# A change to a kernel

A Trainium2 kernel in raw Bass. Each change is traced through the code before it is run; then its result is given, and at the end why.

## The inputs

From the reference program:

~~~python
D_MODEL = 1024
BATCH = 1
SEQ = 256
DEPTH = 1
GDN_HEADS = 4
GDN_DK = 128
GDN_DV = 128
ML_HEADS = 4
ML_DK = 128
ML_DV = 128
CONV_WIDTH = 4
CHUNK = 64
GATE_SOFTCAP = 15.0
N_EXPERTS = 32
TOP_K = 4
D_EXPERT = 1024
SWIGLU_LIMIT = 7.0
SWIGLU_ALPHA = 1.702
EXPERT_BLOCK = 256
NORM_EPS = 1e-6
GDN_QK = GDN_HEADS * GDN_DK
GDN_V = GDN_HEADS * GDN_DV
ML_QK = ML_HEADS * ML_DK
ML_V = ML_HEADS * ML_DV
IN_WIDTHS = (GDN_QK, GDN_QK, GDN_V, GDN_V, GDN_HEADS, GDN_HEADS,
             ML_QK, ML_QK, ML_V, ML_V, ML_HEADS, ML_HEADS,
             D_MODEL, D_MODEL)
D_IN = sum(IN_WIDTHS)
SPLIT_POINTS = [int(s) for s in np.cumsum(IN_WIDTHS)[:-1]]
kernel_name = "hybrid_gdn_mlstm_moe_block"
~~~

The reference program's inputs, by name, type and shape:

~~~text
x: float32 [1, 256, 1024]
norm_mix: float32 [1, 1024]
w_in: float32 [1, 1024, 6160]
gdn_conv: float32 [1, 4, 1536]
gdn_a_log: float32 [1, 4]
gdn_dt_bias: float32 [1, 4]
gdn_norm: float32 [1, 128]
ml_conv: float32 [1, 4, 1024]
ml_b_i: float32 [1, 4]
ml_b_f: float32 [1, 4]
ml_norm: float32 [1, 512]
w_up_gdn: float32 [1, 512, 1024]
w_up_ml: float32 [1, 512, 1024]
w_out: float32 [1, 1024, 1024]
norm_ffn: float32 [1, 1024]
w_router: float32 [1, 1024, 32]
b_router: float32 [1, 32]
w_gate_up: float32 [1, 32, 1024, 2048]
b_gate_up: float32 [1, 32, 2048]
w_down: float32 [1, 32, 1024, 1024]
b_down: float32 [1, 32, 1024]
norm_final: float32 [1024]
~~~

## The kernel

This version passes the check below. Parts that the changes do not touch are left out, as marked.

~~~python
from contextlib import ExitStack
import concourse.bass as bass
from concourse import mybir
F32 = mybir.dt.float32
I32 = mybir.dt.int32
U32 = mybir.dt.uint32
BF16 = mybir.dt.bfloat16
ALU = mybir.AluOpType
ACT = mybir.ActivationFunctionType
AX = mybir.AxisListType
P = 128
GATE_SOFTCAP = 15.0
# ... lines 13 to 16 left out
HALF = 512
SLOTS = 64
RING = 8
DOUBLES = 10
MIXER_PLACES = 4
PIECE = 2048
TAPS = 4
def decoder_layer(nc, x, norm_mix, w_in, gdn_conv, gdn_a_log, gdn_dt_bias, gdn_norm, ml_conv,
                  ml_b_i, ml_b_f, ml_norm, w_up_gdn, w_up_ml, w_out, norm_ffn, w_router,
                  b_router, w_gate_up, b_gate_up, w_down, b_down, norm_final, out):
    _, S, D = x.shape
    E = w_router.shape[2]
    FE = w_down.shape[2]
    H = gdn_a_log.shape[1]
    DH = gdn_norm.shape[1]
    T = S // P
    KC = D // P
    HC = H * DH // P
# ... lines 35 to 56 left out
    PW = PIECE // KC
# ... lines 58 to 62 left out
    OUT_FIRST = UP_FIRST + 4
    MOE_FIRST = OUT_FIRST + 4
    GU, DN = 0, 1
    doubles, released = [], []
    def weights_of(g):
        return GROUPS[g][:1] if g == SHARED else GROUPS[g]
    def fetch_down(g):
        doubles.extend((DN, col, side) for side in range(2) for col in weights_of(g))
    for g in range(N_GROUPS):
        a, b = GROUPS[g]
        doubles.extend((GU, a, i) for i in range(KC // 2))
        if g != SHARED:
            released.extend((GU, a, i) for i in range(KC // 2))
        if g > 0:
            fetch_down(g - 1)
            released.extend((DN, col, side) for side in range(2) for col in weights_of(g - 1))
        if g != SHARED:
            doubles.extend((GU, b, i) for i in range(KC // 2))
# ... lines 81 to 83 left out
    doubles.extend((GU, LONE, i) for i in range(KC // 2))
    released.extend((GU, LONE, i) for i in range(KC // 2))
    fetch_down(N_GROUPS - 1)
    released.extend((DN, col, side) for side in range(2) for col in weights_of(N_GROUPS - 1))
    doubles.extend((DN, LONE, side) for side in range(2))
    released.extend((DN, LONE, side) for side in range(2))
    release_of = {d: i for i, d in enumerate(released)}
    assert len(set(doubles)) == len(release_of) == 6 * E
    with ExitStack() as ctx:
        def sb(name, shape, dt=F32):
            return ctx.enter_context(nc.sbuf_tensor(name, shape, dt))
        sems = {}
        def sem(name):
            if name not in sems:
                sems[name] = ctx.enter_context(nc.semaphore(name))
            return sems[name]
        ring = sb("ring", [P, DOUBLES, 2 * PIECE])
# ... lines 101 to 104 left out
        def mixer_only(n):
            at_early[0] += n
            assert at_early[0] <= 2 * PIECE
# ... lines 108 to 110 left out
        xs = sb("xs", [P, T, D])
        hn = sb("hn", [P, T, D])
# ... lines 113 to 130 left out
        om = hn[:, 0, :].rearrange("p (t c) -> p t c", t=T)
        og = hn[:, 1, :].rearrange("p (t c) -> p t c", t=T)
        scal_rows = ltm[0:4 * H, 0, :, :].rearrange("p t i -> p (t i)")
        scr = cvm[:, 2 * HC - 2:2 * HC, :].rearrange("p a s -> p (a s)")
        ident = sb("ident", [P, P])
# ... lines 136 to 148 left out
        fnorm = sb("fnorm", [P, D])
# ... lines 150 to 168 left out
        ss = sb("ss", [P, 2 * H])
        rstd = sb("rstd", [P, 2 * H])
# ... lines 171 to 190 left out
        picked = sb("picked", [3 * E, 2, SLOTS], BF16)
        load8 = sb("load8", [P, E])
        top8 = sb("top8", [P, 8])
        top8i = sb("top8i", [P, 8], U32)
        heavy = sb("heavy", [P, 1])
        shift27 = sb("shift27", [P, 1])
        of_last = sb("of_last", [P, T])
        at_heavy = sb("at_heavy", [P, E])
        moved = sb("moved", [P, T, E])
        of_heavy = sb("of_heavy", [P, T])
        ids = sb("ids", [1, XCOLS], I32)
        ecol = sb("ecol", [P, 1])
        rankT = cvm[0:E, 2 * HC - 2, :]
        eq = dead_k[:, S:S + T * TOP_K * E].rearrange("p (t j e) -> p t j e", t=T, j=TOP_K)
        at_prm = [0]
        def by_expert(n):
            at_prm[0] += n
            return prm[0:E, at_prm[0] - n:at_prm[0]]
        again, order, cntc, heavy_col = by_expert(MORE), by_expert(MORE), by_expert(1), by_expert(1)
# ... lines 210 to 219 stand in the diff
        xT = cvg[:, 0:4, :].rearrange("p a (b s) -> p (a b) s", b=2)
        act = cvg[:, 4:8, :].rearrange("p (e a) s -> p e (a s)", e=2)
        actT = cvg[:, 8:12, :].rearrange("p (e a) s -> p e (a s)", e=2)
        glu_g = cvm[:, 0:2, :].rearrange("p a s -> p (a s)")
        glu_u = cvm[:, 2:4, :].rearrange("p a s -> p (a s)")
        glu_s = cvm[:, 4:6, :].rearrange("p a s -> p (a s)")
        scat_left = onehot
        actT_left = act[:, 1, :]
        ysb = vb[:, :, :, :].rearrange("p h t i -> p (h t i)")
        bdn = ysb[0:E, :]
        logitsT = dead_k[0:E, 0:S]
        x2T = cvg[:, 0:KC, :]
        def landed(eng, j):
# ... lines 233 to 247 stand in the diff
        def here(eng, d):
            name, before = full(place_at[d])
            eng.wait_ge(sem(name), 16 * (before + turn_at[d] + 1))
        def done_with(eng, d):
            eng.wait_ge(sem("double_done"), release_of[d] + 1)
        def gate_up_done(eng, g, e):
            if g == SHARED and e == 0:
                eng.wait_ge(sem("shared_first_done"), 1)
            else:
                done_with(eng, (GU, LONE if g == N_GROUPS else weights_of(g)[min(e, len(weights_of(g)) - 1)], KC // 2 - 1))
        def down_done(eng, g):
            done_with(eng, (DN, weights_of(g)[-1], 1))
        def left_count(eng):
            return eng.value_load(n_left[0:1, 0:1], min_val=0, max_val=EXTRA)
        w_in_v = w_in.rearrange("l (k p) c -> p (l k) c", p=P)
        up_v = [w.rearrange("l (k p) c -> p (l k) c", p=P) for w in (w_up_ml, w_up_gdn)]
        out_v = w_out.rearrange("l (k p) c -> p (l k) c", p=P)
        gu_v = w_gate_up.rearrange("l e (i p j) c -> (l e) p i (j c)", p=P, j=2)
        dn_v = w_down.rearrange("l e (m p j) c -> (l e) p m (j c)", p=P, j=4)
        def by_block(place, k):
            return place.rearrange("p (k c) -> p k c", k=k)
        def slot3(s, k):
            return by_block(ring[:, s // 2, (s % 2) * PIECE:(s % 2 + 1) * PIECE], k)
        block = ctx.enter_context(nc.Block())
        @block.sync
        def _(sp):
            for t in range(T):
                sp.dma_start(xs[:, t, :], x.rearrange("b (t p) d -> p (b t) d", p=P)[:, t, :]).then_inc(sem(f"x{t}_loaded"), 16)
            at = 0
            for src, name in ((gdn_conv, "l w (c p) -> (l w c) p"), (ml_conv, "l w (c p) -> (l w c) p"),
                              (norm_mix, "l (c p) -> (l c) p"), (norm_ffn, "l (c p) -> (l c) p")):
                v = src.rearrange(name, p=P)
                sp.dma_start(prm[at:at + v.shape[0], :], v).then_inc(sem("prm_loaded"), 16)
                at += v.shape[0]
            for dst, src in ((sbias[:, 0:H], gdn_dt_bias), (sbias[:, 2 * H:3 * H], ml_b_i), (sbias[:, 3 * H:4 * H], ml_b_f),
                            (alog[:, :], gdn_a_log)):
                sp.dma_start(dst, src.rearrange("l c -> (l c)").partition_broadcast(P)).then_inc(sem("sbias_loaded"), 16)
            def put(s, src, k):
                sp.dma_start(slot3(s, k), src).then_inc(sem(f"w_full{s}"), 16)
            def fetch(i, e):
                kind, col, part = doubles[i]
                src = (gu_v, dn_v)[kind][bass.ds(e, 1), :, part, :].rearrange("e p c -> p e c")
                sp.dma_start(by_block(double(doubles[i]), 1), src).then_inc(sem(full(place_at[doubles[i]])[0]), 16)
            def fixed(col):
                return STAND_IN + 1 + col
            for j in range(MOE_FIRST):
                if j >= RING:
                    sp.wait_ge(sem("piece_done"), j - RING + 1)
                if j < N_IN:
                    put(j % RING, w_in_v[:, :, in_cols[j]:in_cols[j] + PW], KC)
                elif j < OUT_FIRST:
                    i = j - UP_FIRST
                    put(j % RING, up_v[i // 2][:, :, (i % 2) * HALF:(i % 2 + 1) * HALF], HC)
                else:
                    i = j - OUT_FIRST
                    put(j % RING, out_v[:, 2 * i:2 * i + 2, :], 2)
                if j == RING:
                    fetch(0, fixed(0))
            for i in range(1, DOUBLES):
                s = ring_order[i]
                if s == 5:
                    sp.wait_ge(sem("piece_done"), N_IN - 1)
                elif s == 8:
                    sp.wait_ge(sem("piece_done"), N_IN)
                elif s == 9:
                    sp.wait_ge(sem("piece_done"), MOE_FIRST)
                elif s in (6, 7):
                    sp.wait_ge(sem("og_ready"), T)
                else:
                    sp.wait_ge(sem("piece_done"), UP_FIRST + 2 * s + 2)
# ... lines 318 to 324 stand in the diff
                        sp.wait_ge(sem("items_ready"), 1)
# ... lines 326 to 331 stand in the diff
                    one = sp.value_load(ids[0:1, bass.ds(LEFT + n, 1)], min_val=0, max_val=E - 1)
                    sp.wait_ge(sem("sums_done"), n * T + T)
                    for i in range(6):
                        src = gu_v[bass.ds(one, 1), :, i, :] if i < 4 else dn_v[bass.ds(one, 1), :, i - 4, :]
                        sp.dma_start(by_block(ring[:, i, :], 1),
                                     src.rearrange("e p c -> p e c")).then_inc(sem(full(i)[0]), 16)
            for t in range(T):
                sp.wait_ge(sem("result_ready"), t + 1)
                sp.dma_start(out.rearrange("b (t p) d -> p (b t) d", p=P)[:, t, :], hn[:, t, :]).then_inc(sem("stored"), 16)
            sp.wait_ge(sem("stored"), 16 * T)
        @block.gpsimd
        def _(pool):
            n = [0]
            def link(ins):
                n[0] += 1
                ins.then_inc(sem("pool_step"), 1)
                pool.wait_ge(sem("pool_step"), n[0])
            link(pool.memset(ident[:, :], 0.0))
            pool.affine_select(out=ident[:, :], in_=ident[:, :], compare_op=ALU.not_equal, fill=1.0, base=0,
                               pattern=[[-1, P]], channel_multiplier=1).then_inc(sem("ident_ready"), 1)
# ... lines 352 to 382 left out
            for i in range(3):
                own = slice(i * E, (i + 1) * E)
# ... lines 385 to 391 left out
        assert MOE_FIRST % RING == 0
        @block.tensor
        def _(pe):
            def proj(j):
# ... lines 396 to 401 left out
                w = slot3(j % RING, KC)
# ... lines 403 to 410 left out
            def transposes(src, banks, signal):
                for i, s in enumerate(src):
                    mm = pe.transpose(B[banks[i // 4]][:, (i % 4) * P:(i % 4 + 1) * P], s, ident[:, :])
                    if i % 4 == 3 or i == len(src) - 1:
# ... lines 415 to 429 left out
            def keep_busy(n, at=7):
                for i in range(n):
                    pe.matmul(B[at][:, 0:P], ident[:, :], ident[:, :], start=True, stop=True)
            keep_busy(12)
            pe.wait_ge(sem("prm_loaded"), 64)
            pe.transpose(B[4][:, 0:96], prm[:, :], ident[0:96, 0:96]).then_inc(sem("prm_turned"), 1)
            keep_busy(8)
            for t in range(T):
                pe.wait_ge(sem("hn_ready"), t + 1)
                transposes([hn[:, t, k * P:(k + 1) * P] for k in range(KC)], [2 * t, 2 * t + 1], "h_turned")
# ... lines 440 to 445 left out
            for t in range(T):
                mm = pe.transpose(B[5][:, t * 4 * H:(t + 1) * 4 * H], scal_rows[:, t * P:(t + 1) * P], ident[0:4 * H, 0:4 * H])
# ... lines 448 to 453 left out
            pe.matmul(B[5][:, 64 + 2 * H:64 + 4 * H], triu[:, :], g8[:, 1, :], start=True, stop=False,
                      skip_group_check=True)
            pe.matmul(B[5][:, 64 + 3 * H:64 + 4 * H], ones[:, :], g8[:, 0, H:2 * H], start=False, stop=True,
                      skip_group_check=True)
            pe.matmul(B[5][:, 96:96 + H], ones[:, :], g8[:, 0, 0:H], start=True, stop=True,
                      skip_group_check=True).then_inc(sem("cum_done"), 1)
            proj(2)
            pe.wait_ge(sem("row_source_ready"), 1)
            for t in range(T):
                pe.transpose(B[5][0:2 * H, 128 + t * P:128 + (t + 1) * P], rowsrc[:, t, :], ident[:, :])
            for t in range(T):
                mm = pe.transpose(B[4][0:H, 128 + t * P:128 + (t + 1) * P], acol[:, t, :], ident[:, :])
# ... lines 466 to 473 left out
            for t in range(T):
                mm = pe.transpose(B[5][:, 480 + t * H:480 + (t + 1) * H], cmrow[:, t * P:(t + 1) * P], ident[0:H, 0:H])
            mm.then_inc(sem("runmax_turned"), 1)
            def spread(src, first, banks, signal):
                n = src.shape[0]
                for h in range(H):
                    mm = pe.matmul(B[banks[h // 2]][:, (h % 2) * S:(h % 2 + 1) * S],
                                   ident[0:n, first + h:first + h + 1].to_broadcast([n, P]), src[:, :],
# ... lines 482 to 508 left out
            def level_t1(m):
                pe.wait_ge(sem("level_ready"), m + 1)
                per_head((0, 1), "t1_done",
                         lambda h, t: (ltm[:, h, t, :], ident[:, :] if m == 0 else inv[:, h, t, :]))
# ... lines 513 to 581 left out
            def lift(i):
# ... lines 583 to 588 left out
                src = cvm[:, 0:HC, :]
                w = slot3(j % RING, HC)
                for c in range(4):
                    for k in range(HC):
                        mm = pe.matmul(B[6 + c // 2][:, (c % 2) * S:(c % 2 + 1) * S], w[:, k, c * P:(c + 1) * P],
                                       src[:, k, :], start=(k == 0), stop=(k == HC - 1))
                mm.then_inc(sem("piece_done"), 1)
            def lift_chunk(i, t, banks):
                landed(pe, UP_FIRST + 2 + i)
                w = slot3((UP_FIRST + 2 + i) % RING, HC)
                for c in range(4):
                    for k in range(HC):
                        at = (c % 2) * S + t * P
                        mm = pe.matmul(B[banks[c // 2]][:, at:at + P], w[:, k, c * P:(c + 1) * P],
# ... lines 603 to 626 left out
            def out_product(i, k, t, n):
                kk = 2 * i + k
                return pe.matmul(B[2 * t + n], gate_g[:, kk, t * P:(t + 1) * P],
                                 slot3((OUT_FIRST + i) % RING, 2)[:, k, n * HALF:(n + 1) * HALF],
# ... lines 631 to 645 left out
            for t in range(T):
                pe.wait_ge(sem("x2_ready"), t + 1)
                transposes([xs[:, t, k * P:(k + 1) * P] for k in range(KC)], [4 + 2 * t, 5 + 2 * t], "x2_turned")
# ... lines 649 to 656 left out
            for t in range(T):
                mm = pe.transpose(B[1][:, t * E:(t + 1) * E], logitsT[:, t * P:(t + 1) * P], ident[0:E, 0:E])
            mm.then_inc(sem("logits_done"), 1)
            def gather(n, b):
                for k in range(KC // 2 * b, KC // 2 * (b + 1)):
                    for t in range(T):
                        by_row = hn[:, t, :].rearrange("s (i p j) -> s i j p", p=P, j=2)
# ... lines 664 to 666 left out
            def open_gate_up(n, e):
# ... lines 668 to 670 left out
                for half in range(2):
                    for side in range(2):
                        at = side * FE + half * HALF
                        pe.matmul(B[4 + half][side * SLOTS:(side + 1) * SLOTS, :], picked[:, e, :], bgu[:, at:at + HALF],
                                  start=True, stop=False, skip_group_check=True)
            def gate_up_row(k, e, w, after=None):
                for half in range(2):
                    for side in range(2):
                        at = side * FE + half * HALF
                        mm = pe.matmul(B[4 + half][side * SLOTS:(side + 1) * SLOTS, :], xT[:, k, e * SLOTS:(e + 1) * SLOTS],
                                       w[:, (k % 2) * PIECE + at:(k % 2) * PIECE + at + HALF], start=False,
                                       stop=(k == KC - 1), skip_group_check=True)
                return mm
            def gate_up(n, e):
# ... lines 685 to 687 left out
                    pe.wait_ge(sem("xT_ready"), n * 2 + 2)
                elif e == 1:
                    pe.wait_ge(sem("xT_ready"), 2)
                if e == 1:
                    open_gate_up(n, 1)
                for i in range(KC // 2):
                    if n == 0 and e == 0 and i % 2 == 0:
                        pe.wait_ge(sem("xT_ready"), i // 2 + 1)
                    d = (GU, col, i)
                    here(pe, d)
                    for k in (2 * i, 2 * i + 1):
                        mm = gate_up_row(k, e, double(d))
                    if not keeps:
                        mm.then_inc(sem("double_done"), 1)
                    elif i == KC // 2 - 1:
                        mm.then_inc(sem("shared_first_done"), 1)
            def down(n, sides=(0, 1)):
                if sides[0] == 0:
                    pe.wait_ge(sem("turned_copied"), n * 2 + 2)
# ... lines 707 to 715 stand in the diff
                                mm = pe.matmul(B[6 + half][e * SLOTS:(e + 1) * SLOTS, :], actT[:, e, at:at + SLOTS],
                                               by_block(double(of[e]), 4)[:, j, half * HALF:(half + 1) * HALF],
                                               start=(side == 0 and j == 0), stop=(side == 1 and j == 3),
# ... lines 719 to 726 stand in the diff
                                       by_block(w, 4)[:, j, half * HALF:(half + 1) * HALF],
                                       start=(side == 0 and j == 0), stop=(side == 1 and j == 3),
                                       skip_group_check=True)
                return mm
            def turn_act(n, e, to):
                pe.wait_ge(sem("act_ready"), n * 2 + (e + 1))
                by_row = act[:, e, :].rearrange("s (p j) -> s j p", j=4)
                for c in range(4):
                    mm = pe.transpose(B[to][:, c * P:(c + 1) * P], by_row[:, c, :], ident[:, :])
                mm.then_inc(sem("act_turned"), 1)
            def turn_weighted(n, to):
                pe.wait_ge(sem("weighted_ready"), n * (2 * T) + 2 * T)
                for t in range(T):
                    mm = pe.transpose(B[to][:, t * P:(t + 1) * P], weighted[:, t, :], ident[:, :])
                mm.then_inc(sem("weighted_turned"), 1)
            def scatter(n):
                pe.wait_ge(sem("y_copied"), n * 2 + 2)
                pe.wait_ge(sem("scat_ready"), n + 1)
                for t in range(T):
                    for half in range(2):
                        mm = pe.matmul(B[2 * t + half], scat[:, t, :], ysb[:, half * HALF:(half + 1) * HALF],
                                       start=False, stop=False, skip_group_check=True)
                mm.then_inc(sem("scattered"), 1)
            def seed_sums():
# ... lines 751 to 753 left out
                for t in range(T):
                    for half in range(2):
                        pe.matmul(B[2 * t + half], gatesT[:, t * P:(t + 1) * P], bdn[:, half * HALF:(half + 1) * HALF],
                                  start=True, stop=False, skip_group_check=True)
# ... lines 758 to 760 left out
            at = T * E
            pe.matmul(B[1][:, at:at + E], striu[:, :], chosen[:, 0, :], start=True, stop=True)
            pe.matmul(B[1][:, at + E:at + 2 * E], striu[:, :], chosen[:, 1, :], start=True, stop=False)
            pe.matmul(B[1][:, at + E:at + 2 * E], ones[:, :], chosen[:, 0, :], start=False,
# ... lines 765 to 771 left out
            for t in range(T):
                pe.transpose(B[0][0:E, t * P:(t + 1) * P], gates[:, t, :], ident[:, :])
            for t in range(T):
                pe.transpose(B[1][0:E, t * P:(t + 1) * P], lg[:, t, :], ident[:, :])
# ... lines 776 to 779 left out
            mm.then_inc(sem("counts_done"), 1)
            gate_up(0, 0)
            pe.wait_ge(sem("again_ready"), 1)
            pe.matmul(B[0][0:E, S + 8:S + 8 + MORE], striu[0:E, 0:E], again[:, :], start=True, stop=True)
            pe.matmul(B[0][:, S + 16:S + 16 + MORE], ones[0:E, :], again[:, :], start=True, stop=True).then_inc(sem("order_done"), 1)
            pe.wait_ge(sem("onehot_ready"), 4 * T)
            gather(1, 1)
            gather(1, 0)
            gate_up(0, 1)
            pe.wait_ge(sem("placed_ready"), 1)
            for t in range(T):
                pe.matmul(B[0][:, 32 + t * EXTRA:32 + (t + 1) * EXTRA], gatesT[:, t * P:(t + 1) * P], placed[:, :],
                          start=True, stop=True)
            for t in range(T):
                pe.matmul(B[0][:, 64 + t * EXTRA:64 + (t + 1) * EXTRA], rankT[:, t * P:(t + 1) * P], placed[:, :],
                          start=True, stop=False)
                pe.matmul(B[0][:, 64 + t * EXTRA:64 + (t + 1) * EXTRA], ones[0:E, :], shift[:, :], start=False, stop=True)
            pe.matmul(B[0][:, 96:96 + EXTRA], ecol[0:E, :].to_broadcast([E, P]), placed[:, :], start=True,
                      stop=True).then_inc(sem("extra_done"), 1)
            turn_act(0, 0, 2)
# ... lines 800 to 810 stand in the diff
                turn_act(n, 0, 6)
                scatter(n - 1)
                pe.wait_ge(sem("onehot_ready"), n * (2 * T) + 4 * T)
                gather(n + 1, 1)
                pe.wait_ge(sem("turned_copied"), n * 2 + 1)
                gather(n + 1, 0)
                pe.wait_ge(sem("xT_ready"), n * 2 + 3)
                turn_act(n, 1, 7)
                pe.wait_ge(sem("xT_ready"), n * 2 + 4)
                turn_weighted(n, 6)
                open_gate_up(n + 1, 0)
            last = N_GROUPS - 1
            gate_up(N_GROUPS, 0)
            pe.wait_ge(sem("scat_ready"), N_GROUPS)
            down(last, (0,))
            turn_act(N_GROUPS, 0, 4)
            turn_weighted(N_GROUPS, 5)
            pe.wait_ge(sem("turned_copied"), N_GROUPS * 2 + 1)
            pe.wait_ge(sem("scat_ready"), N_GROUPS + 1)
            keep_busy(8, 4)
            down(last, (1,))
            def scatter_lone():
                for t in range(T):
                    for half in range(2):
                        own = slice(half * SLOTS, (half + 1) * SLOTS)
                        mm = pe.matmul(B[2 * t + half], scat_left[own, t, :], ysb[own, half * HALF:(half + 1) * HALF],
                                       start=False, stop=True, skip_group_check=True)
# ... lines 838 to 845 stand in the diff
            for mm in scatter_lone():
                mm.then_inc(sem("sums_done"), 1)
            left = left_count(pe)
            with pe.If(left > 0):
                with pe.Fori(0, left) as n:
                    pe.wait_ge(sem("picked_ready"), n + ROUNDS * 2 + 1)
                    for k in range(KC):
                        for t in range(T):
                            by_row = hn[:, t, :].rearrange("s (i p j) -> s i j p", p=P, j=2)
                            pe.matmul(B[6 + k // 4][:, (k % 4) * P:(k % 4 + 1) * P], by_row[:, k // 2, k % 2, :],
                                      onehot[:, t, :], start=(t == 0), stop=(t == T - 1))
                    for t in range(T):
                        mm = pe.transpose(B[5][:, t * P:(t + 1) * P], weighted[:, t, :], ident[:, :])
                    mm.then_inc(sem("weighted_turned"), 1)
                    pe.wait_ge(sem("scat_ready"), n + ROUNDS + 1)
                    for half in range(2):
                        for side in range(2):
                            at = side * FE + half * HALF
                            pe.matmul(B[4 + half][side * SLOTS:(side + 1) * SLOTS, :], picked[:, 0, :], bgu[:, at:at + HALF],
                                      start=True, stop=False, skip_group_check=True)
# ... lines 866 to 869 left out
                    mm.then_inc(sem("double_done"), 1)
                    pe.wait_ge(sem("act_ready"), n + ITEMS + 1)
                    by_row = act[:, 0, :].rearrange("s (p j) -> s j p", j=4)
                    for c in range(4):
                        mm = pe.transpose(B[6][:, c * P:(c + 1) * P], by_row[:, c, :], ident[:, :])
                    mm.then_inc(sem("act_turned"), 1)
                    pe.wait_ge(sem("turned_copied"), n + ITEMS + 1)
                    for side in range(2):
                        left_here(pe, 4 + side, n)
                        mm = down_lone(side, ring[:, 4 + side, :])
                    mm.then_inc(sem("double_done"), 1)
                    pe.wait_ge(sem("y_copied"), n * 2 + ROUNDS * 2 + 2)
                    for mm in scatter_lone():
                        mm.then_inc(sem("sums_done"), 1)
        @block.vector
        def _(dve):
# ... lines 886 to 894 left out
            dve.memset(rstd[:, :], 1.0).then_inc(sem("root_warm"), 1)
            link(dve.memset(sbias[:, H:2 * H], 0.0))
            def mean_square(norm, t):
                dve.wait_ge(sem("x_squared"), norm * T + t + 1)
                dve.tensor_scalar(ss[:, t:t + 1], ss[:, t:t + 1], 1.0 / D, NORM_EPS, ALU.mult,
                                  ALU.add).then_inc(sem("mean_square_ready"), 1)
            def normalised(norm, t, done):
                dve.wait_ge(sem("root_ready"), norm * T + t + 1)
                link(dve.reciprocal(rstd[:, t:t + 1], rstd[:, t:t + 1]))
                dve.tensor_scalar(hn[:, t, :], xs[:, t, :], rstd[:, t:t + 1], None, ALU.mult).then_inc(sem(done), 1)
# ... lines 905 to 928 left out
            def conv(j):
                for c in range(2):
# ... lines 931 to 933 left out
                    elif i < 4 * HC:
# ... lines 935 to 937 left out
                    src = B[6 + j % 2][:, c * S:(c + 1) * S]
                    if c == 0:
                        dve.wait_ge(sem("conv_tap3"), 2 * j + 2)
                    for tap in (2, 1, 0):
                        d = TAPS - 1 - tap
                        w = prmT[:, col + tap * stride:col + tap * stride + 1]
                        ins = dve.scalar_tensor_tensor(out=dst[:, d:], in0=src[:, 0:S - d], scalar=w, in1=dst[:, d:],
# ... lines 945 to 997 left out
            for h in range(H):
                src = B[4 + h // 2][:, (h % 2) * S:(h % 2 + 1) * S]
                link(dve.tensor_scalar(pt[:, h, 0:2, :].rearrange("p b i -> p (b i)"), src, acol[:, 0, h:h + 1], 0.0,
                                       ALU.subtract, ALU.max))
                ins = dve.tensor_scalar(pt[:, h, 2, :], src[:, P:S], acol[:, 1, h:h + 1], 0.0, ALU.subtract, ALU.max)
# ... lines 1003 to 1030 left out
            ib = bc(ident[:, :].unsqueeze(1), [P, H * T, P])
# ... lines 1032 to 1046 left out
            def level_dve(m, between=None):
                for b in range(2):
                    dve.wait_ge(sem("t1_done"), 2 * m + b + 1)
                    ins = dve.tensor_copy(t18[:, b * HALF:(b + 1) * HALF], B[b])
# ... lines 1051 to 1055 left out
                if m < len(LEVELS) - 1:
                    for b in range(2):
                        dve.wait_ge(sem("p_done"), 2 * (m - 1) + b + 1)
                        v = invf[:, b * HALF:(b + 1) * HALF]
                        link(dve.tensor_tensor(v, v, B[2 + b], ALU.add))
                for b in range(2):
                    dve.wait_ge(sem("q_done"), 2 * (m - 1) + b + 1)
                    v = invTf[:, b * HALF:(b + 1) * HALF]
# ... lines 1064 to 1098 left out
            def head_norm(o, scratch, t, col):
                v = o[:, t, :]
                link(dve.tensor_tensor(scratch, v, v, ALU.mult))
                link(dve.tensor_reduce(ss[:, col:col + H], scratch.rearrange("p (h i) -> p h i", h=H), AX.X, ALU.add))
# ... lines 1103 to 1106 left out
            dve.tensor_scalar(ss[:, :], ss[:, :], 1.0 / DH, NORM_EPS, ALU.mult, ALU.add).then_inc(sem("ml_ms_ready"), 1)
# ... lines 1108 to 1110 left out
            def gated(o, t, norm, gate, done, signals):
                v = o[:, t, :]
                v3 = v.rearrange("p (h i) -> p h i", h=H)
                link(dve.tensor_tensor(v3, v3, bc(rstd[:, t * H:(t + 1) * H].unsqueeze(2), [P, H, P]), ALU.mult))
# ... lines 1115 to 1120 left out
            link(dve.reciprocal(rstd[:, :], rstd[:, :]))
# ... lines 1122 to 1137 left out
            def gdn_rows(t):
                head_norm(og, scr, t, t * H)
                v = ss[:, t * H:(t + 1) * H]
                dve.tensor_scalar(v, v, 1.0 / DH, NORM_EPS, ALU.mult, ALU.add).then_inc(sem("gdn_ms_ready"), 1)
                dve.wait_ge(sem("gdn_root"), t + 1)
                v = rstd[:, t * H:(t + 1) * H]
# ... lines 1144 to 1178 left out
            for i in range(2):
                dve.wait_ge(sem("piece_done"), UP_FIRST + 2 + i + 1)
                for b in range(2):
                    at = slice(4 * i + 2 * b, 4 * i + 2 * b + 2)
                    v = gate_g[:, at, :].rearrange("p c s -> p (c s)")
                    link(dve.tensor_tensor(v, v, B[(6, 4)[i] + b], ALU.mult))
                    ins = dve.tensor_tensor(v, v, gate_m[:, at, :].rearrange("p c s -> p (c s)"), ALU.add)
# ... lines 1186 to 1188 left out
            def residual(t, done, wait=None):
                for n in range(2):
                    if wait:
                        wait(2 * t + n)
                    v = xs[:, t, n * HALF:(n + 1) * HALF]
                    ins = dve.tensor_tensor(v, v, B[2 * t + n], ALU.add)
                    if n == 0:
                        link(ins)
                ins.then_inc(sem(done), 1)
            def out_bank(i):
                if i < 2 * T - 1:
                    dve.wait_ge(sem("out_bank_done"), i + 1)
                else:
                    dve.wait_ge(sem("piece_done"), MOE_FIRST)
# ... lines 1203 to 1209 left out
            residual(0, "x2_ready", out_bank)
            mean_square(1, 0)
            residual(1, "x2_ready", out_bank)
# ... lines 1213 to 1237 left out
            def glu(n, e):
# ... lines 1239 to 1241 left out
                both = bank45[:, :, :].rearrange("p b (f two) -> p b f two", two=2)
# ... lines 1243 to 1278 left out
            for t in range(T):
                ins = dve.scalar_tensor_tensor(out=lg[:, t, :], in0=B[1][:, t * E:(t + 1) * E], scalar=rstd[:, t:t + 1],
# ... lines 1281 to 1363 left out
            x3 = lambda at: B[0][:, at:at + T * EXTRA].rearrange("p (t k) -> p t k", t=T)
# ... lines 1365 to 1386 left out
            dve.tensor_copy(ysb[SLOTS:P, HALF:D], B[5][SLOTS:P, :]).then_inc(sem("y_copied"), 1)
            left = left_count(dve)
            with dve.If(left > 0):
                with dve.Fori(0, left) as n:
                    dve.wait_ge(sem("sums_done"), n * T + T)
                    for t in range(T):
                        for e in range(2):
                            pos = posx[:, t, bass.ds(LEFT + n, 1)]
                            dve.tensor_scalar(onehot[:, t, e * SLOTS:(e + 1) * SLOTS], siota[:, :], pos, None,
                                              ALU.is_equal).then_inc(sem("onehot_ready"), 1)
                            dve.tensor_scalar(weighted[:, t, e * SLOTS:(e + 1) * SLOTS], siota[:, :], pos,
                                              gatex[:, t, bass.ds(LEFT + n, 1)], ALU.is_equal,
# ... lines 1399 to 1401 left out
                    dve.tensor_copy(picked[:, 0, :], bc(pick[:, bass.ds(LEFT + n, 1)], [3 * E, SLOTS])).then_inc(sem("picked_ready"), 1)
                    dve.wait_ge(sem("weighted_turned"), n + ROUNDS + 1)
                    for b in range(2):
                        dve.tensor_tensor(xT[:, 4 * b:4 * b + 4, :], B[6 + b].rearrange("p (k s) -> p k s", k=4),
                                          bc(ffn_rows[:, 4 * b:4 * b + 4].unsqueeze(2), [P, 4, P]),
                                          ALU.mult).then_inc(sem("xT_ready"), 1)
                    dve.wait_ge(sem("xT_ready"), n * 2 + ROUNDS * 2 + 2)
                    dve.tensor_copy(scat_left.rearrange("p t i -> p (t i)"),
                                    B[5][:, 0:T * P]).then_inc(sem("scat_ready"), 1)
                    dve.wait_ge(sem("double_done"), n * 2 + len(doubles) + 1)
                    both = bank45[:, :, :].rearrange("p b (f two) -> p b f two", two=2)
                    g2 = glu_g.rearrange("p (b f) -> p b f", b=2)
                    u2 = glu_u.rearrange("p (b f) -> p b f", b=2)
                    dve.tensor_scalar(g2, both[:, :, :, 0], SWIGLU_LIMIT, None, ALU.min).then_inc(sem("glu_g_ready"), 1)
                    dve.tensor_scalar(u2, both[:, :, :, 1], SWIGLU_LIMIT, -SWIGLU_LIMIT, ALU.min,
                                      ALU.max).then_inc(sem("gu_taken"), 1)
                    dve.wait_ge(sem("glu_g_ready"), n + ITEMS + 1)
                    dve.wait_ge(sem("gu_taken"), n + ITEMS + 1)
                    dve.scalar_tensor_tensor(out=glu_u, in0=glu_u, scalar=1.0, in1=glu_g, op0=ALU.add,
                                             op1=ALU.mult).then_inc(sem("glu_u_ready"), 1)
                    dve.wait_ge(sem("glu_u_ready"), n + ITEMS + 1)
                    dve.wait_ge(sem("glu_s_ready"), n + ITEMS + 1)
# ... lines 1424 to 1437 stand in the diff
            se.wait_ge(sem("root_warm"), 1)
            se.activation(rstd[:, :], rstd[:, :], ACT.Sqrt).then_inc(sem("root_warmed"), 1)
            se.dma_start(wsc[:, :, 0:2 * H], w_in_v[:, :, c_ga:c_ga + 2 * H]).then_inc(sem("scal_loaded"), 16)
            se.dma_start(wsc[:, :, 2 * H:4 * H], w_in_v[:, :, c_mi:c_mi + 2 * H]).then_inc(sem("scal_loaded"), 16)
            def squares(t):
                se.activation(hn[:, t, :], xs[:, t, :], ACT.Square, accum_out=ss[:, t:t + 1]).then_inc(sem("x_squared"), 1)
            def root(norm, t):
                se.wait_ge(sem("mean_square_ready"), norm * T + t + 1)
                se.activation(rstd[:, t:t + 1], ss[:, t:t + 1], ACT.Sqrt).then_inc(sem("root_ready"), 1)
            for t in range(T):
                se.wait_ge(sem(f"x{t}_loaded"), 16)
                squares(t)
            for t in range(T):
                root(0, t)
            se.dma_start(gnorm[:, :], gdn_norm.rearrange("l c -> (l c)").partition_broadcast(P)).then_inc(sem("tail_params"), 16)
            se.dma_start(mnorm[:, :], ml_norm.rearrange("l c -> (l c)").partition_broadcast(P)).then_inc(sem("tail_params"), 16)
            se.dma_start(brt[:, :], b_router.rearrange("l c -> (l c)").partition_broadcast(P)).then_inc(sem("tail_params"), 16)
            se.dma_start(fnorm[:, :], norm_final.partition_broadcast(P)).then_inc(sem("tail_params"), 16)
            se.dma_start(wr[:, :, :], w_router.rearrange("l (k p) e -> p (l k) e", p=P)).then_inc(sem("tail_params"), 16)
            se.dma_start(ffn_rows[:, :].rearrange("p (i j) -> p i j", j=2),
# ... lines 1458 to 1468 left out
            def tap3(j):
                se.wait_ge(sem("piece_done"), j + 1)
                for c in range(2):
# ... lines 1472 to 1474 left out
                    elif i < 4 * HC:
# ... lines 1476 to 1478 left out
                    at = col + (TAPS - 1) * stride
                    se.activation(dst, B[6 + j % 2][:, c * S:(c + 1) * S], ACT.Identity,
                                  scale=prmT[:, at:at + 1]).then_inc(sem("conv_tap3"), 1)
# ... lines 1482 to 1488 left out
            def square(first):
                se.wait_ge(sem("conv_silu"), first + HC)
                se.activation(attn[:, :, :, :].rearrange("p h t i -> p h (t i)"), cvg[:, first:first + HC, :],
                              ACT.Square).then_inc(sem("squares_ready"), 1)
# ... lines 1493 to 1534 left out
            for j in range(CONV_PIECES, N_IN):
# ... lines 1536 to 1538 left out
                if j < GATE_FIRST:
                    dst, func = ((mv_s, ACT.Identity), (z_s, ACT.Silu), (mo_s, ACT.Sigmoid))[(j - NAT_FIRST) // 2]
                    o = dst[:, :, (j % 2) * PW:(j % 2 + 1) * PW]
                    src = B[6 + j % 2].rearrange("p (t c) -> p t c", t=T)
                else:
                    i = j - GATE_FIRST
                    o = (gate_g if i < 4 else gate_m)[:, 2 * (i % 4):2 * (i % 4) + 2, :].rearrange("p c s -> p (c s)")
                    src, func = B[6 + j % 2], ACT.Sigmoid
                se.activation(o, src, func).then_inc(sem("proj_taken"), 1)
                if j == 18:
                    se.wait_ge(sem("ml_ms_ready"), 1)
                    se.activation(rstd[:, :], ss[:, :], ACT.Sqrt).then_inc(sem("ml_root"), 1)
            for t in range(T):
                se.wait_ge(sem("gdn_ms_ready"), t + 1)
                se.activation(rstd[:, t * H:(t + 1) * H], ss[:, t * H:(t + 1) * H], ACT.Sqrt).then_inc(sem("gdn_root"), 1)
            for t in range(T):
                se.wait_ge(sem("x2_ready"), t + 1)
                squares(t)
# ... lines 1557 to 1564 left out
            def take_turned(n, e, at):
                se.wait_ge(sem("act_turned"), n * 2 + (e + 1))
                se.activation(actT[:, e, :], B[at], ACT.Identity).then_inc(sem("turned_copied"), 1)
            def take_y(n):
                down_done(se, n)
                for half in range(2):
                    se.activation(ysb[:, half * HALF:(half + 1) * HALF], B[6 + half], ACT.Identity).then_inc(sem("y_copied"), 1)
# ... lines 1572 to 1576 left out
            for n in range(1, N_GROUPS):
                sigmoid(n, 0)
                take_y(n - 1)
                sigmoid(n, 1)
                take_turned(n, 0, 6)
                take_turned(n, 1, 7)
            sigmoid(N_GROUPS, 0)
            se.wait_ge(sem("act_turned"), N_GROUPS * 2 + 1)
            se.activation(actT_left, B[4], ACT.Identity).then_inc(sem("turned_copied"), 1)
            take_y(N_GROUPS - 1)
            done_with(se, (DN, LONE, 1))
            se.wait_ge(sem("scattered"), N_GROUPS)
            se.activation(ysb[0:SLOTS, 0:HALF], B[4][0:SLOTS, :], ACT.Identity).then_inc(sem("y_copied"), 1)
            left = left_count(se)
            with se.If(left > 0):
                with se.Fori(0, left) as n:
                    se.wait_ge(sem("glu_g_ready"), n + ITEMS + 1)
                    se.activation(glu_s, glu_g, ACT.Sigmoid, scale=SWIGLU_ALPHA).then_inc(sem("glu_s_ready"), 1)
                    se.wait_ge(sem("act_turned"), n + ITEMS + 1)
                    se.activation(actT_left, B[6], ACT.Identity).then_inc(sem("turned_copied"), 1)
# ... lines 1597 to 1606 stand in the diff
        "ml_norm", "w_up_gdn", "w_up_ml", "w_out", "norm_ffn", "w_router", "b_router", "w_gate_up", "b_gate_up",
        "w_down", "b_down", "norm_final"]
def kernel(**inputs):
    import numpy as np
    import concourse.bacc as bacc
    from concourse.bass_utils import run_bass_kernel_spmd
    nc = bacc.Bacc("TRN2", target_bir_lowering=False, num_devices=1, dynamic_dma_scratch_size=1024)
    arrays, args = {}, []
    for name in _INS:
        a = np.ascontiguousarray(inputs[name])
        arrays[f"in_{name}"] = a
        args.append(nc.dram_tensor(f"in_{name}", a.shape, mybir.dt.from_np(a.dtype), kind="ExternalInput").ap())
    out = nc.dram_tensor("out_0", inputs["x"].shape, F32, kind="ExternalOutput").ap()
    decoder_layer(nc, *args, out)
    r = run_bass_kernel_spmd(nc, [arrays], core_ids=[0])
    return r.results[0]["out_0"]
~~~

## The check

Each version is built for the chip and then run in the instruction-level simulator with its race detector on. The run must end, and the outputs must be finite and agree with the reference within bounds. A version can fail by a data race, a semaphore race, a deadlock, NaN or inf, wrong values, a read of memory that it has not written, or a refusal by the build. The simulator fills memory that was never written with NaN and refuses most reads of bytes that still belong to an earlier tile. The race detector takes semaphore waits and drains, with what follows from them, as order. Queue order serves between TensorE's matmuls and transposes, except in the row-tile case below; on another engine it does not order a compute instruction's write after an earlier compute instruction's read, whatever the distance. It also counts as data races, when nothing orders them, two engines on one PSUM bank and 32-partition quadrant, reads included; two matmuls from different row tiles of one tiling mode into one bank and quadrant; and two Pool instructions in which different Q7 cores both read or both write the same 16 partitions, the cores being counted from each operand's start partition. A wait on an engine's compute instruction covers its earlier compute instructions. Most reads of SBUF or PSUM bytes last written under another tensor's name are refused, padding included.

## Change 1, to the kernel above

~~~diff
--- before.py
+++ after.py
@@ -210,10 +210,10 @@
         totals = sb("totals", [P, MORE])
         place = by_expert(MORE * EXTRA).rearrange("e (r k) -> e r k", r=MORE)
         placed, shift = by_expert(EXTRA), by_expert(EXTRA)
-        bank = [ctx.enter_context(nc.psum_tensor(f"bank{i}", [P, HALF], F32)) for i in range(4)]
+        sums = [ctx.enter_context(nc.psum_tensor(f"bank{2 * t}{2 * t + 1}", [P, 2, HALF], F32)) for t in range(T)]
         bank45 = ctx.enter_context(nc.psum_tensor("bank45", [P, 2, HALF], F32))
         bank67 = ctx.enter_context(nc.psum_tensor("bank67", [P, 2, HALF], F32))
-        B = [b[:, :] for b in bank] + [bank45[:, 0, :], bank45[:, 1, :], bank67[:, 0, :], bank67[:, 1, :]]
+        B = [sums[t][:, n, :] for t in range(T) for n in range(2)] + [bank45[:, 0, :], bank45[:, 1, :], bank67[:, 0, :], bank67[:, 1, :]]
         onehot = ltm[:, 0, :, :]
         weighted = ltm[:, 1, :, :]
         scat = ltm[:, 2, :, :]
@@ -233,15 +233,19 @@
             eng.wait_ge(sem(f"w_full{j % RING}"), 16 * (j // RING + 1))
         def double(d):
             return ring[:, place_at[d], :]
+        HALVED = doubles[-4:]
         place_at, turn_at, turns = {}, {}, [0] * DOUBLES
         for i, d in enumerate(doubles):
             s = ring_order[i] if i < DOUBLES else place_at[released[i - DOUBLES]]
             place_at[d], turn_at[d] = s, turns[s]
-            turns[s] += 1
+            turns[s] += 2 if d in HALVED else 1
         def full(place):
             if place < MIXER_PLACES:
                 return f"w_full{2 * place}", MOE_FIRST // RING
             return f"ring_full{place}", 0
+        def half_here(eng, d, half):
+            name, before = full(place_at[d])
+            eng.wait_ge(sem(name), 16 * (before + turn_at[d] + 1 + half))
         def left_here(eng, place, n):
             name, before = full(place)
             eng.wait_ge(sem(name), n * 16 + 16 * (before + turns[place] + 1))
@@ -318,7 +322,7 @@
                 assert doubles[i][1] < FIXED
                 fetch(i, fixed(doubles[i][1]))
             expert = {col: fixed(col) for col in range(FIXED)}
-            for i in range(DOUBLES, len(doubles)):
+            for i in range(DOUBLES, len(doubles) - len(HALVED)):
                 col = doubles[i][1]
                 if col not in expert:
                     if len(expert) == FIXED:
@@ -326,6 +330,15 @@
                     expert[col] = sp.value_load(ids[0:1, col:col + 1], min_val=0, max_val=E - 1)
                 sp.wait_ge(sem("double_done"), i - DOUBLES + 1)
                 fetch(i, expert[col])
+            def fetch_half(d, half):
+                at = slice(half * PIECE, (half + 1) * PIECE)
+                src = dn_v[bass.ds(expert[d[1]], 1), :, d[2], at].rearrange("e p c -> p e c")
+                sp.dma_start(by_block(double(d)[:, at], 1), src).then_inc(sem(full(place_at[d])[0]), 16)
+            for pair in (HALVED[0:2], HALVED[2:3], HALVED[3:4]):
+                sp.wait_ge(sem("double_done"), doubles.index(pair[-1]) - DOUBLES + 1)
+                for half in range(2):
+                    for d in pair:
+                        fetch_half(d, half)
             left = left_count(sp)
             with sp.If(left > 0):
                 with sp.Fori(0, left) as n:
@@ -707,9 +720,12 @@
                     pe.wait_ge(sem("xT_ready"), n * 2 + 4)
                 for side in sides:
                     of = [(DN, weights_of(n)[min(e, len(weights_of(n)) - 1)], side) for e in range(2)]
-                    for d in of:
-                        here(pe, d)
                     for j in range(4):
+                        for d in of:
+                            if d in HALVED:
+                                half_here(pe, d, j // 2)
+                            elif j == 0:
+                                here(pe, d)
                         at = j * P + side * SLOTS
                         for half in range(2):
                             for e in range(2):
@@ -719,8 +735,10 @@
                                                skip_group_check=True)
                                 if j == 3 and half == 1 and (e == 1 or of[0] != of[1]):
                                     mm.then_inc(sem("double_done"), 1)
-            def down_lone(side, w):
+            def down_lone(side, w, wait=None):
                 for j in range(4):
+                    if wait and j % 2 == 0:
+                        wait(j // 2)
                     at = j * P + side * SLOTS
                     for half in range(2):
                         mm = pe.matmul(B[4 + half][half * SLOTS:(half + 1) * SLOTS, :], actT_left[:, at:at + SLOTS],
@@ -800,11 +818,18 @@
             turn_weighted(0, 1)
             open_gate_up(1, 0)
             turn_act(0, 1, 3)
+            def add_residual():
+                for t in range(T):
+                    for half in range(2):
+                        pe.matmul(B[2 * t + half], ident[:, :], xs[:, t, half * HALF:(half + 1) * HALF],
+                                  start=False, stop=False, skip_group_check=True)
             for n in range(1, N_GROUPS):
                 gate_up(n, 0)
                 pe.wait_ge(sem("scat_ready"), n)
                 if n == 1:
                     seed_sums()
+                if n == 4:
+                    add_residual()
                 down(n - 1)
                 gate_up(n, 1)
                 pe.wait_ge(sem("y_copied"), n * 2)
@@ -838,8 +863,7 @@
                     yield mm
             for side in range(2):
                 d = (DN, LONE, side)
-                here(pe, d)
-                down_lone(side, double(d)).then_inc(sem("double_done"), 1)
+                down_lone(side, double(d), lambda half: half_here(pe, d, half)).then_inc(sem("double_done"), 1)
                 if side == 0:
                     scatter(last)
             pe.wait_ge(sem("y_copied"), N_GROUPS * 2 + 2)
@@ -1424,14 +1448,12 @@
                     dve.tensor_tensor(act[:, 0, :], glu_u, glu_s, ALU.mult).then_inc(sem("act_ready"), 1)
                     dve.wait_ge(sem("sums_done"), n * T + 2 * T)
             for t in range(T):
-                dve.wait_ge(sem("sums_done"), t + 1)
-                residual(t, "x3_ready")
-            for t in range(T):
                 mean_square(2, t)
             for t in range(T):
                 dve.wait_ge(sem("root_ready"), 2 * T + t + 1)
                 link(dve.reciprocal(rstd[:, t:t + 1], rstd[:, t:t + 1]))
-                dve.scalar_tensor_tensor(out=hn[:, t, :], in0=xs[:, t, :], scalar=rstd[:, t:t + 1], in1=fnorm[:, :],
+                dve.scalar_tensor_tensor(out=hn[:, t, :].rearrange("p (n c) -> p n c", n=2), in0=sums[t][:, :, :],
+                                         scalar=rstd[:, t:t + 1], in1=fnorm[:, :].rearrange("p (n c) -> p n c", n=2),
                                          op0=ALU.mult, op1=ALU.mult).then_inc(sem("result_ready"), 1)
         @block.scalar
         def _(se):
@@ -1597,10 +1619,12 @@
                     se.wait_ge(sem("double_done"), n * 2 + len(doubles) + 2)
                     se.activation(ysb[0:SLOTS, 0:HALF], B[4][0:SLOTS, :], ACT.Identity).then_inc(sem("y_copied"), 1)
                     se.activation(ysb[SLOTS:P, HALF:D], B[5][SLOTS:P, :], ACT.Identity).then_inc(sem("y_copied"), 1)
+                    se.wait_ge(sem("sums_done"), n * T + 2 * T)
             se.activation(rstd[:, :], rstd[:, :], ACT.Sqrt).then_inc(sem("root_warmed"), 1)
             for t in range(T):
-                se.wait_ge(sem("x3_ready"), t + 1)
-                squares(t)
+                se.wait_ge(sem("sums_done"), t + 1)
+                se.activation(xs[:, t, :].rearrange("p (n c) -> p n c", n=2), sums[t][:, :, :], ACT.Square,
+                              accum_out=ss[:, t:t + 1]).then_inc(sem("x_squared"), 1)
             for t in range(T):
                 root(2, t)
 _INS = ["x", "norm_mix", "w_in", "gdn_conv", "gdn_a_log", "gdn_dt_bias", "gdn_norm", "ml_conv", "ml_b_i", "ml_b_f",
~~~

### Trace

1. Hunks, in order.
- PSUM: four `bank{i}` tensors become `sums[t]` of [P, 2, 512]. `B[0..3]` are now `sums[t][:, n, :]`.
- `HALVED = doubles[-4:]`. Its entries advance `turns` by 2. `half_here` waits on the place's semaphore at `turn_at + 1 + half`.
- The SP fetch loop stops 4 short. `fetch_half` then issues eight 2048-column DMAs.
- `down` waits per `j`; `down_lone` takes a `wait`.
- `add_residual` puts eight-fold less than a group's work on PE: four matmuls of `ident` by `xs` into B[0..3], at n == 4.
- The lone `down` passes `half_here`.
- DVE loses the `sums_done` waits and `residual`, and its last operation reads `sums[t]`.
- ACT gains a `sums_done` wait in the left loop, and its last squares read `sums[t]` and write `xs`.

2. PSUM space and shapes. T = 256/128 = 2, so there are two tensors of 4 KiB per partition plus bank45 and bank67: 16 KiB, eight banks as before. `B[2t+n]` is `sums[t][:, n, :]`, the same form as `bank45[:, 0, :]`. Each matmul still writes at most 512 fp32 in one bank.

3. Which entries are halved? `fetch_down(N_GROUPS - 1)` appends (DN,a,0), (DN,b,0), (DN,a,1), (DN,b,1), and then come (DN,LONE,0) and (DN,LONE,1). The total is 6·32 = 192. With a two-weight last group, HALVED is indices 188 to 191: a and b side 1, then LONE sides 0 and 1. The pairs `[0:2]`, `[2:3]`, `[3:4]` match.

4. Can SP wait for ever? Index 189 waits for `double_done` >= 180, 190 for 181 and 191 for 182. `released` ends with two DN LONE (190, 191), four DN last (186 to 189) and four GU LONE (182 to 185). Counts 180 to 182 therefore need nothing past index 181, all of it gate-up work done before the halved weights are used. Waiting for 180 also covers entry 188, whose own requirement was 179. No cycle appears.

5. Are the bytes right? `double(d)[:, at]` is [P, 2048], and the source is `dn_v[..., d[2], at]`, also 2048 columns of the 4 by 1024 `(j c)` row. Half 0 holds j = 0, 1 and half 1 holds j = 2, 3; `j // 2` picks the same. `expert[d[1]]` exists: the last group's columns were fetched for side 0 at 186 and 187, and LONE for gate-up.

6. Do the counts add up? Suppose a place has `before` = b and `turn_at` = u at its halved entry. Both DMAs add 16, so the total goes from 16(b+u) to 16(b+u+2). `half_here(0)` waits for 16(b+u+1) and `half_here(1)` for 16(b+u+2). `left_here` uses `turns[place] + 1`, with `turns` at u+2, so its first wait is 16(b+u+3), which fits one more DMA. The totals are right.

7. Does the middle value identify the first half? For the pair, SP issues a half 0, b half 0, a half 1, b half 1, with no wait between. The two DMAs for a both do `.then_inc(sem(full(place_at[d])[0]), 16)` on one semaphore and may be in flight together. For LONE side 0 the two are issued back to back. The Trainium skill's DMA page, on why a DMA increments its semaphore by 16, states that with two DMAs in flight on one semaphore a wait for the earlier multiple can pass before the first has fully landed, because the second's early engine completions fill the count.

8. Could another order save it? Both DMAs are on the SP queue. The same skill page states that completion is not FIFO per issuing engine and that two DMAs through the same engine are not ordered; each of the 16 engines posts its +1 by itself. With 15 increments of half 0 and 1 of half 1, the count is 16(b+u+1), and PE passes `half_here(pe, d, 0)`. No line makes SP wait for the first half before it issues the second. The wait can thus be met by different increments, and PE may read columns 0 to 2047 too early.

9. Was such a wait already present on these semaphores? `put(j)` waits for `piece_done` >= j - RING + 1 before refilling a slot, and PE consumed the previous piece after its own full wait. A full double is refetched only after `double_done`. The left loop refills a place after `sums_done`. `x{t}_loaded` has one name per t, and `prm_loaded` is awaited at its total of 64. So every earlier wait on a place's semaphore had one DMA in flight. The middle wait is new.

10. `add_residual`. The output is `ident.T @ xs`, which is x2, added with start=False. At n == 1 `seed_sums` opened the banks with start=True over all 128 partitions and 512 columns, so the bits are set. 192 doubles at 12 per two-weight group (6 for the shared one, 6 for LONE) give 16 groups, so n == 4 occurs. `xs` was already waited for on PE by `x2_ready` up to T. Its next writer is ACT's last square, after `sums_done`, which follows these matmuls on PE. That closes it.

11. Tail. The removed DVE waits were `sums_done` t + 1. DVE now waits for `x_squared` 2T + t + 1, which ACT posts after `sums_done`. Before writing `hn`, it waits for `root_ready` 2T + 1; root(2, 0) comes after both squares on ACT, so PE and ACT are finished with both `sums` tensors. DVE reads `sums[0]` with no other engine on those banks. One PSUM tensor input with `fnorm` in SBUF is legal, and the skill's advanced-details page allows reads over several PSUM banks. ACT reads `sums[0]` while PE may write `sums[1]`: these are different banks.

12. Left loop. ACT's new wait n·T + 2T matches DVE's. With left = 0, the wait t + 1 is met by the two increments from `scatter_lone`, in order.

13. Weighing. Arithmetic, space, PSUM order and the tail all hold. The halved fetches remain: a wait at the middle value of a semaphore that two unordered DMAs raise. This is present in the program whatever the timing, and begins at `down(last, (1,))`. The early read of the ring bytes is its consequence, so the ambiguous wait is the fault expected to be named first.

Verdict before the run: it fails with a semaphore race (chance of passing: 7 in 100).

### Result

The version failed with a semaphore race.

~~~text
SemaphoreRace: PE (I-5327) waits for semaphore $117 ring_full6 >= 304, which can be met by SP (I-1407) (incremented it to 304) and also by SP (I-1417) (incremented it to 320): on hardware the wait may pass after either.
~~~

## Trying a fix

Steps 7 and 8 found this. PE's I-5327 waits in `half_here` for half 0; SP's I-1407 and I-1417 are the two `fetch_half` copies that raise `ring_full6` to 304 and 320. All four `HALVED` entries need separate counts; the idle odd `w_full` semaphores supply them.

~~~diff
--- before.py
+++ after.py
@@ -239,12 +239,16 @@
             s = ring_order[i] if i < DOUBLES else place_at[released[i - DOUBLES]]
             place_at[d], turn_at[d] = s, turns[s]
-            turns[s] += 2 if d in HALVED else 1
+            turns[s] += 1
         def full(place):
             if place < MIXER_PLACES:
                 return f"w_full{2 * place}", MOE_FIRST // RING
             return f"ring_full{place}", 0
+        def half_name(d, half):
+            return f"w_full{2 * HALVED.index(d) + 1}" if half else full(place_at[d])[0]
         def half_here(eng, d, half):
-            name, before = full(place_at[d])
-            eng.wait_ge(sem(name), 16 * (before + turn_at[d] + 1 + half))
+            if half:
+                eng.wait_ge(sem(half_name(d, 1)), 16 * (MOE_FIRST // RING + 1))
+            else:
+                here(eng, d)
         def left_here(eng, place, n):
             name, before = full(place)
@@ -334,5 +338,5 @@
                 at = slice(half * PIECE, (half + 1) * PIECE)
                 src = dn_v[bass.ds(expert[d[1]], 1), :, d[2], at].rearrange("e p c -> p e c")
-                sp.dma_start(by_block(double(d)[:, at], 1), src).then_inc(sem(full(place_at[d])[0]), 16)
+                sp.dma_start(by_block(double(d)[:, at], 1), src).then_inc(sem(half_name(d, half)), 16)
             for pair in (HALVED[0:2], HALVED[2:3], HALVED[3:4]):
                 sp.wait_ge(sem("double_done"), doubles.index(pair[-1]) - DOUBLES + 1)
~~~

`w_full1`, `w_full3`, `w_full5` and `w_full7` serve only mixer pieces and end at 16 * (MOE_FIRST // RING), all awaited by PE before SP is released. Each then takes one second half, and half 0 is alone on its place's semaphore. `left_here` matches the single turn, and no semaphore is added. An unprinted use of an odd `w_full` or a hidden fault in the tail remains the risk; a pass is likely. Chance of passing: 88 in 100.

The patched version passed the check.

The pass confirms that separate counts remove the reported race; the patched version was not run on a chip. The patch cures the fault: each half has a semaphore with no other DMA in flight, and all eight copies, `add_residual` and the new tail stay. It gives up nothing of the change and adds no wait. That PE awaited every mixer piece on the odd `w_full` names rests partly on left-out lines. No other printed place needs mending.

## Why change 1 failed

The deciding rule is on the Trainium skill's DMA page: two DMAs in flight on one semaphore can fill each other's count, so only their joint total is certain. Before the change, one whole copy per turn and `double_done` before the refill kept this place safe.

A chip could be harmed: PE could multiply with bytes of half 0 that have not landed. The page reports such stale reads on trn2; this kernel's case is not run on a chip.

The trace in hindsight. The forecast before the run was right. Steps 7 and 8 decided it.

Step 4 is false in "all of it gate-up work": counts 180 to 182 also include every earlier release, among them `(DN, col, side)` of earlier groups. The order of the last ten entries is printed, given two weights in the last group; what stands just before them rests partly on left-out lines.

Step 1 is false in "eight-fold less than a group's work": `gate_up` alone has 8 × 4 = 32 matmuls per expert, 64 for two, against the four added.

Step 3 assumes a two-weight last group. Step 13's "begins at `down(last, (1,))`" stays likely, since the message names no weight. The patched version keeps `add_residual` and the new tail and passes, so the checker finds no fault in them there; no run tested either alone.

To carry over. When one DMA is split into two so that a consumer can start after the first part, check whether both raise the same semaphore. Unless the second part's increments are ordered after the first part has landed, or after the consumer's wait, a wait at the middle value does not prove that the first part has landed.
